# A change to a kernel

A Trainium2 kernel in raw Bass. Each change is traced through the code before it is run; then its result is given, and at the end why.

## The inputs

From the reference program:

~~~python
D_MODEL = 1024
BATCH = 1
SEQ = 512
DEPTH = 2
CHUNK = 64
Q_BLOCK = 128
D_MIX = D_MODEL
SSD_WIDTH = D_MIX // 2
SSD_HEAD_DIM = 64
SSD_HEADS = SSD_WIDTH // SSD_HEAD_DIM
SSD_GROUPS = 2
SSD_HPG = SSD_HEADS // SSD_GROUPS
SSD_STATE = 128
SSD_CONV = 4
SSD_CONV_DIM = SSD_WIDTH + 2 * SSD_GROUPS * SSD_STATE
SSD_IN = SSD_WIDTH + SSD_CONV_DIM + SSD_HEADS
FOX_WIDTH = D_MIX // 4
FOX_HEAD_DIM = 64
FOX_HEADS = FOX_WIDTH // FOX_HEAD_DIM
FOX_IN = 3 * FOX_WIDTH + FOX_HEADS
SCONV_WIDTH = D_MIX - SSD_WIDTH - FOX_WIDTH
SCONV_K = 3
SCONV_IN = 3 * SCONV_WIDTH
D_IN_PROJ = SSD_IN + FOX_IN + SCONV_IN
D_FF = 2816
ALPHA = (2 * DEPTH) ** 0.25
BETA = (8 * DEPTH) ** -0.25
LN_EPS = 1e-5
RMS_EPS = 1e-5
N_SUB = 3
_first_inputs = first_inputs
_narrow_inputs = first_inputs
GRID_W = 64
CTX_LEN = 256
N_MIXERS = 2
GQA_HEADS = 16
GQA_KV_HEADS = 4
GQA_GROUP = GQA_HEADS // GQA_KV_HEADS
GQA_HEAD_DIM = D_MODEL // GQA_HEADS
MLA_HEADS = 16
MLA_Q_RANK = (3 * D_MODEL) // 8
def setup_inputs(seed=0):
    out = dict(first_inputs(seed))
    for name, value in second_inputs(seed + 1).items():
        if name != "x":
            out[name + "_2"] = value
    return out
def setup_inputs(seed=0):
    import zlib
    import numpy as np
    out = dict(_drawn_inputs(seed))
    spreads = {}
    factors = {'fox_f_bias': 4.432,
     'ctx_2': 4.912,
     'gqa_q_norm_2': 8.0,
     'gqa_k_norm_2': 8.0,
     'mla_q_norm_2': 8.0,
     'mla_kv_norm_2': 8.0}
    for name, (base, spread) in spreads.items():
        noise = np.random.default_rng([zlib.crc32(name.encode()), seed]).standard_normal(out[name].shape)
        drawn = base * np.exp(spread * noise) if base else spread * noise
        out[name] = __import__('jax').numpy.asarray(drawn.astype(out[name].dtype))
    for name, factor in factors.items():
        out[name] = (out[name] * factor).astype(out[name].dtype)
    return out
~~~

## The kernel

This version passes the check below. Parts that the changes do not touch are left out, as marked.

~~~python
from contextlib import ExitStack
import concourse.bass as bass
from concourse import mybir
F32 = mybir.dt.float32
F32R = mybir.dt.float32r
ALU = mybir.AluOpType
ACT = mybir.ActivationFunctionType
AX_X = mybir.AxisListType.X
P = 128
D = 1024
DC = D // P
SEQ = 512
CTX = 256
KEYS = SEQ + CTX
HALF = 256
NT_OF = {"lat": SEQ, "ctx": CTX}
# ... lines 17 to 23 left out
SLOT = 2048
RAW = 4
UNROLL = 4
# ... lines 27 to 29 left out
FOX_H, HD = 4, 64
XBC, Z, FQ, FK, CG, XIN, BG = 0, 8, 12, 14, 16, 18, 20
NPROJ = 22
NEG = -1e30
GQA_KV = 4
HEADS = 16
ROPE = 32
QC, KVC = 3, 2
MOD = 24
ADA_UNITS = MOD // 2
# ... lines 40 to 43 left out
        self.streams, self.src, self.row, self.dst = streams, src, row, dst
# ... lines 45 to 47 left out
        self.events = 1 if evac == "gateup" else self.tiles
        self.nbuf = 4 if row or (self.tiles >= 2 and len(streams) == 1) else 2
        self.norm = None
# ... lines 51 to 54 left out
        self.lo, self.hi, self.m, self.u0, self.a0, self.p0 = lo, hi, m, u0, a0, p0
class Part:
    def __init__(self, st, c0, idx, nidx):
        self.st, self.c0, self.idx, self.nidx = st, c0, idx, nidx
        self.cs = slice(c0, c0 + HALF)
class Norm:
    def __init__(self, name, eps, m, streams=("lat",)):
        self.name, self.eps, self.m, self.streams = name, eps, m, streams
        self.prev = self.next = None
        self.parts, self.side = [], {}
def schedule():
    both = ("lat", "ctx")
# ... lines 67 to 121 left out
    parts = ADA_UNITS * ada_parts(0)
# ... lines 123 to 125 left out
    events = 4
    side = {"lat": 0, "ctx": 0}
    n_parts = n_normed = 0
    for j, item in enumerate(sched):
# ... lines 130 to 134 left out
        if item[0] in ("norm", "ctx_in"):
# ... lines 136 to 147 left out
    for item in sched:
        if item[0] in ("norm", "ctx_in"):
# ... lines 150 to 172 left out
    first = 0
# ... lines 174 to 177 left out
        first = full * UNROLL
# ... lines 179 to 184 left out
        yield a, b, next((seg for seg in ln.ada if seg.lo + shift <= a < seg.hi + shift), None)
def at(i, n=1):
# ... lines 187 to 214 left out
def build(nc, t_in, out):
    sched = schedule()
    unit_tiles = number(sched)
    cols, n_params = param_table()
    with ExitStack() as ctx:
        arena_bytes = 212800
        arena = ctx.enter_context(nc.sbuf_tensor("arena", [P, arena_bytes // 4], F32))
        base = 16512
        used = {}
        def place(name, shape, dt, offset):
            size = 4
            for d in shape[1:]:
                size *= d
            used[name] = (offset, offset + size)
            assert offset + size <= arena_bytes, (name, offset + size)
            return nc.alloc_sbuf_tensor_at(name, shape, dt, offset=base + offset)
        def after(*names):
            return (max(used[n][1] for n in names) + 31) // 32 * 32
        def sem(name):
            return ctx.enter_context(nc.semaphore(name))
# ... lines 235 to 237 left out
        raw = place("raw", [P, RAW, SLOT], F32, after("h_lo"))
        w_hi = place("w_hi", [P, 2, SLOT], F32R, after("raw"))
        w_lo = place("w_lo", [P, 2, SLOT], F32R, after("w_hi"))
        par = place("par", [P, n_params], F32, after("w_lo"))
# ... lines 242 to 246 left out
        blocks = place("blocks", [P, P], F32, after("negmask"))
        swaps = place("swaps", [P, 2, P], F32, after("blocks"))
# ... lines 249 to 253 left out
        eps_t = place("eps_t", [P, 3], F32, after("aff_ctx"))
# ... lines 255 to 260 left out
        kept = place("kept", [P, 2 * MOD], F32, arena_bytes - 8 * MOD)
        A = after("hc_lo")
# ... lines 263 to 279 left out
        for st in ("lat", "ctx"):
# ... lines 281 to 306 left out
        q_t = place("q_t", [P, DC, KEYS], F32, A)
        k_t = place("k_t", [P, 2, KEYS], F32, after("q_t"))
        gv = place("gv", [P, 6, GQA_KV * HD], F32, after("k_t"))
# ... lines 310 to 319 stand in the diff
        gprob = place("gprob", [P, 4, KEYS], F32, used["gp"][0])
        assert after("gprob") <= used["gcos"][0]
# ... lines 322 to 327 stand in the diff
        kpe = place("kpe", [P, KEYS], F32, after("mv"))
        mcos = place("mcos", [P, 2, SEQ], F32, after("kpe"))
        mp = place("mp", [P, 2, KEYS], F32, ctx0)
# ... lines 331 to 359 left out
        ps = ctx.enter_context(nc.psum_tensor("ps", [P, 8, SEQ], F32))
        B_SUM, B_SQ, B_ADA = (4, 6, 4), 5, 7
# ... lines 362 to 367 left out
        NT = NT_OF
        COL0 = {"lat": 0, "ctx": SEQ}
        def pc(name, i=0, n=1):
            return par[:, cols[name][0] + i:cols[name][0] + i + n]
        def operand(ln, st):
            if ln.src == "hid":
                return HID[st] if ln.name.startswith("mlp") else (hid_hi, hid_lo)
            if ln.src == "ckvn":
                return ckvn_hi[:, :, COL0[st]:COL0[st] + NT[st]], ckvn_lo[:, :, COL0[st]:COL0[st] + NT[st]]
            return {"h": H[st], "cqn": (cqn_hi, cqn_lo)}[ln.src]
# ... lines 378 to 394 left out
            return 2 if part.c0 else tile_bank(ln, DC - 1, "lat") if len(ln.streams) > 1 else 3
        def tile_bank(ln, tile, st):
            return tile % ln.nbuf + (2 if st == "ctx" else 0)
        s_par = sem("params_loaded")
        s_x = sem("x_loaded")
        s_rope = sem("rope_tables_loaded")
# ... lines 401 to 405 left out
        s_wlo = sem("weights_split")
        s_tile = sem("tile_ready")
        s_part = sem("ada_partial_products")
        s_ada = sem("ada_unit_used")
        s_asum = sem("ada_unit_summed")
        s_keep = sem("ada_sums_kept")
        s_evac = sem("tile_evacuated")
# ... lines 413 to 469 left out
        n_sq = sem("norm_squared")
        n_ms = sem("norm_mean_squares")
        n_sd = sem("norm_deviations")
# ... lines 473 to 478 stand in the diff
        t_hh = sem("att_head_rounded")
# ... lines 480 to 501 left out
        def flat(bank):
            return ps[:, bank:bank + 2, :].rearrange("p a t -> p (a t)")[:, 0:KEYS]
        B_PT, B_OUT, NPT, NPROB = 4, 6, 3, 4
# ... lines 505 to 525 left out
        gqa = Attention("gqa", None, [("lat", 0, 0, 6), ("lat", 256, 0, 6), ("ctx", 512, 4, 2)], gprob, (gp_hi, gp_lo),
                        (gv_hi, gv_lo), 9)
        mla = Attention("mla", gqa, [("lat", 0, 0, 6), ("lat", 256, 0, 6)], mprob, (mp_hi, mp_lo), (mv_hi, mv_lo), 9)
        ATT = {"gqa": gqa, "mla": mla}
        KEPT = {"gqa": 7, "mla": 9}
        MK_HI, MK_LO = (3, 2), (1, 0)
        def half(s):
            return slice((s % 2) * HD, (s % 2 + 1) * HD)
        def pair(s):
# ... lines 535 to 541 stand in the diff
                self.hid = 0
                self.h_chunks = 0
                self.nsq = self.nms = self.nout = self.rope = 0
# ... lines 545 to 575 left out
        def _(eng):
# ... lines 577 to 582 left out
            for item in sched:
# ... lines 584 to 615 left out
                if item[0] == "lin" and item[1].name == "mix_out_1":
                    ln = item[1]
                    eng.wait_ge(s_tile, ln.t0 + 1)
                    eng.dma_start(x_ctx[:, :, :], t_in["ctxT"].rearrange("(c p) t -> p c t", p=P)).then_inc(s_x, 16)
# ... lines 620 to 630 stand in the diff
                    for s in range(HEADS):
                        r, slot = half(s), s % 2
                        if s >= 2:
                            eng.wait_ge(t_s, mla.scored(s - 2))
# ... lines 635 to 638 left out
                        eng.wait_ge(t_hl, mla.h0 + 2 * pair(s) + 2)
                        eng.dma_start(mks[r, MK_HI[slot], :].bitcast(F32), mk_hi[r, :].bitcast(F32)).then_inc(t_op[slot], 16)
                        eng.dma_start(mks[r, MK_LO[slot], :].bitcast(F32), mk_lo[r, pair(s), :].bitcast(F32))\
                           .then_inc(t_op[slot], 16)
# ... lines 643 to 649 stand in the diff
                    eng.wait_ge(s_tile, item[1].t0 + 1)
                    eng.dma_start(mcos[:, :, :], t_in["rope_mla"]).then_inc(s_rope, 16)
            for part in sched[-1][1].parts:
# ... lines 653 to 658 left out
        def _(eng):
# ... lines 660 to 707 left out
            def modulated(norm):
                eng.wait_ge(s_vec, w.vec + (7 if norm.name else 3) * len(norm.streams))
                for part in norm.parts:
                    x, h32 = X[part.st], sq_h[part.st]
                    g, b, _, _ = affine(norm, part.st)
                    for k in range(DC):
                        if norm.name:
# ... lines 715 to 722 stand in the diff
                        eng.wait_ge(s_n32, DC * part.idx + k + 1)
                        if norm.name:
                            _, _, g, b = affine(norm, part.st)
                            eng.tensor_scalar(x[:, k, part.cs], x[:, k, part.cs], g[:, k:k + 1], b[:, k:k + 1], ALU.mult,
# ... lines 727 to 732 stand in the diff
                    if kind == "gqa":
                        eng.wait_ge(t_hh, a.h0 + p + 1)
                        eng.tensor_tensor(gq_lo[:, p, :], q_t[:, p, :], gq_hi[:, :].bitcast(F32), ALU.subtract)\
# ... lines 736 to 757 left out
            for j, item in enumerate(sched):
                if item[0] in ("norm", "ctx_in"):
                    if item[0] == "norm":
                        first_sums(item[1])
# ... lines 762 to 768 stand in the diff
                    eng.wait_ge(m_sp, NSP * (w.mixer + 1))
                    for it in range(8):
# ... lines 771 to 773 left out
                        eng.tensor_copy(ss["ab"][:, :, :], a_row[:, c, 4 * g:4 * g + 4].unsqueeze(2)
# ... lines 775 to 781 stand in the diff
                    attention("mla")
        N_CONST = 5 + 3 + 4 + 2
        @block.scalar
        def _(eng):
# ... lines 786 to 790 left out
            def round_weights(ln, i, it, pos):
                slot = (ln.g0 + pos) % 2
                raw_ready(eng, slot, ln.g0 + pos, it)
                eng.activation(w_hi[:, slot, 0:ln.width], raw[:, slot, 0:ln.width], ACT.Copy).then_inc(s_whi, 1)
# ... lines 795 to 803 left out
                    eng.activation(gate_t[:, pos % 2, 0:SEQ], ps[:, tile_bank(ln, 2 * pos, "lat"), :], ACT.Silu)\
# ... lines 805 to 851 left out
            def linear(ln, following):
                if len(ln.streams) > 1 and ln.n > 1:
                    return both_streams(ln, following)
                lag = min(2, ln.n)
                for lo, hi, _ in runs(ln, 2, lag, ln.n):
                    for it, u, i in steps(eng, lo, hi):
                        eng.wait_ge(s_tile, (i - 2) * ln.tiles + (ln.t0 + ln.tiles))
                        round_weights(ln, i, it, lo + u)
                        evacuate(ln, i - 2, it, lo + u - 2)
                finish(ln, lag, following)
                if ln.evac in ("gateup", "relu2"):
                    w.hid += ln.n * ln.events
# ... lines 864 to 970 left out
            def mixer(l):
# ... lines 972 to 1029 left out
                for t in range(DC):
                    eng.wait_ge(src[t][1], src[t][2])
# ... lines 1032 to 1049 stand in the diff
                for t in range(KVC):
                    eng.activation(msq[:, t, :], ckv[:, t, :], ACT.Square).then_inc(n_sq, 1)
                for t in range(QC):
                    eng.activation(msq[:, KVC + t, 0:SEQ], cq[:, t, :], ACT.Square).then_inc(n_sq, 1)
# ... lines 1054 to 1066 left out
                w.nout += QC + KVC + 2
                w.rope += 1
# ... lines 1069 to 1076 stand in the diff
                            eng.wait_ge(t_op[slot], a.op0 + (32 if kind == "gqa" else 96) * p)
# ... lines 1078 to 1083 stand in the diff
                def round_k(p):
# ... lines 1085 to 1095 stand in the diff
                else:
                    eng.activation(qpe_hi[:, :, :], qpe[:, :, :], ACT.Copy).then_inc(t_sh, 1)
# ... lines 1098 to 1145 left out
            for j, item in enumerate(sched):
# ... lines 1147 to 1151 left out
                elif item[0] == "lin":
                    if not preceded(j):
# ... lines 1154 to 1166 stand in the diff
                elif item[0] == "mla":
                    w.rope += 4
                    attention("mla")
        @block.tensor
        def _(eng):
# ... lines 1172 to 1182 left out
            def passes(out, hi_w, lo_w, hi_x, lo_x, first, last):
                eng.matmul(out, lo_w, hi_x, start=first, stop=False, skip_group_check=True)
                eng.matmul(out, hi_w, lo_x, start=False, stop=False, skip_group_check=True)
                return eng.matmul(out, hi_w, hi_x, start=False, stop=last, skip_group_check=True)
# ... lines 1187 to 1205 left out
            def close(norm, j):
# ... lines 1207 to 1212 left out
                eng.matmul(ps[:, B_SUM[j], 0:HALF], ones[:, :], X[part.st][:, DC - 1, c], start=False, stop=True,
                           skip_group_check=True).then_inc(s_total, 1)
# ... lines 1215 to 1221 stand in the diff
                    if ln.name in ("gqa_o", "mla_o"):
# ... lines 1223 to 1239 left out
                    def pair(u, p, k, qs=(0, 1)):
                        for q in qs:
                            mm = part_mm(u, q, p, k, tile_bank(ln, u * ln.tpu + q, p.st))
                            if p is parts[-1] and k == DC - 1:
                                mm.then_inc(s_tile, 1)
# ... lines 1245 to 1347 left out
                if norm:
# ... lines 1349 to 1354 stand in the diff
                        main(1, 1)
# ... lines 1356 to 1373 left out
            def mixer(l):
# ... lines 1375 to 1459 left out
                for g in range(2):
# ... lines 1461 to 1463 left out
                    mm.then_inc(m_ms, 1)
                w.mixer += 1
# ... lines 1466 to 1489 stand in the diff
                for c0, n, bank in ((0, SEQ, 0), (SEQ, CTX, 1)):
# ... lines 1491 to 1510 left out
            def attention(kind):
                a = ATT[kind]
                (vh, vl), (ph, pl) = a.v, a.p
                n = len(a.units)
# ... lines 1515 to 1521 stand in the diff
                def scores(i, t):
                    if i >= n:
                        return
                    s, _, q0, kb0, nkb = a.units[i]
# ... lines 1526 to 1531 stand in the diff
                    for c in range(0, nkb * P, SEQ):
# ... lines 1533 to 1540 stand in the diff
                            mm = passes(o, mqs_hi[r, s % 2, qs], mqs_lo[r, s % 2, qs], mks[r, MK_HI[s % 2], ks],
                                        mks[r, MK_LO[s % 2], ks], True, True)
                    mm.then_inc(t_s, 1)
# ... lines 1544 to 1588 left out
            for j, item in enumerate(sched):
# ... lines 1590 to 1595 left out
                elif item[0] == "lin":
# ... lines 1597 to 1610 stand in the diff
                elif item[0] == "mla":
                    rope_mla()
                    eng.wait_ge(r_out, 3 * w.rope)
                    attention("mla")
        @block.vector
        def _(eng):
# ... lines 1617 to 1621 left out
            def split_weights(ln, i, it, pos):
                slot = (ln.g0 + pos) % 2
                eng.wait_ge(s_whi, i + (ln.g0 + 1))
                eng.tensor_tensor(w_lo[:, slot, 0:ln.width], raw[:, slot, 0:ln.width],
                                  w_hi[:, slot, 0:ln.width].bitcast(F32), ALU.subtract).then_inc(s_wlo, 1)
# ... lines 1627 to 1660 left out
                    eng.tensor_tensor(val_t[:, pos % 2, 0:SEQ], ps[:, tile_bank(ln, 2 * pos + 1, "lat"), :],
                                      gate_t[:, pos % 2, 0:SEQ], ALU.mult).then_inc(s_evac, 1)
# ... lines 1663 to 1740 left out
            def linear(ln, following):
                lag = min(2, ln.n)
                eng.wait_ge(s_evac, ln.e0)
                if ln.evac == "resid":
                    eng.wait_ge(s_xa, DC * w.parts)
                if len(ln.streams) > 1 and ln.n > 1:
                    both_streams(ln, following)
                else:
                    for lo, hi, seg in runs(ln, 2, lag, ln.n):
                        for it, u, i in steps(eng, lo, hi):
                            split_weights(ln, i, it, lo + u)
                            evacuate(ln, i - 2, it, lo + u - 2)
                            ada(seg, i - 2, it, lo + u - 2)
                    finish(ln, lag, following)
                w.events = ln.e0 + ln.n * ln.events + ln.extra
                if ln.evac in ("gateup", "relu2"):
                    w.hid += ln.n * ln.events
# ... lines 1758 to 1833 left out
            def inverse(norm, j):
                part = norm.parts[j]
                r = rstd[part.st][:, part.cs]
                eng.wait_ge(s_sd, part.nidx + 1)
                eng.reciprocal(r, r).then_inc(s_rstd, 1)
# ... lines 1839 to 1889 left out
                def tile(m):
                    eng.wait_ge(s_tile, ln.t0 + m + 1)
                    if m == 6:
                        eng.wait_ge(s_cent, w.cent + 4 * len(norm.streams))
                    for st in ln.streams:
                        x = X[st][:, m, :]
                        a = eng.scalar_tensor_tensor(x, ps[:, tile_bank(ln, m, st), 0:NT[st]],
                                                     MODT[st][:, ln.gate[st], 2 * DC + m:2 * DC + m + 1], x, ALU.mult,
                                                     ALU.add)
                    a.then_inc(s_evac, 1)
                    if m == 2 and norm.next:
                        vectors_of(norm)
                    elif m == 4:
                        eng.wait_ge(s_evac, tile_evac(norm, 3))
                        shifted(norm, (0, 1))
                    elif m == 5:
                        eng.wait_ge(s_evac, tile_evac(norm, 5))
                        shifted(norm, (2, 3))
                        shifted_sums(norm, 5)
                    elif m == 6:
                        shifted_sums(norm, 6)
# ... lines 1911 to 2127 left out
            def rotate(x, tab, tmp, b, r):
                eng.wait_ge(r_sw, r + 1)
                eng.tensor_tensor(tmp, ps[:, 4 + b, :], tab[:, 1, :], ALU.mult).then_inc(r_out, 1)
# ... lines 2131 to 2150 stand in the diff
                o = w.nout
                for p, (x, n, width, gain) in enumerate(((ckv, KVC, KEYS, "mkv_norm"), (cq, QC, SEQ, "mq_norm"))):
                    r = msd[:, p, 0:width]
                    eng.wait_ge(n_sd, w.nms + p + 1)
# ... lines 2155 to 2169 left out
            def rope_mla():
                eng.wait_ge(s_evac, w.events)
                for j in range(4):
                    if j >= 2:
                        eng.wait_ge(r_out, 3 * (w.rope + j - 1))
                    rotate(qpe[:, j, :], mcos, mp[:, j % 2, 0:SEQ], j % 2, w.rope + j)
# ... lines 2176 to 2194 stand in the diff
                        r = rope_rows(s)
                        eng.wait_ge(t_sh, a.sh0 + s + 2)
# ... lines 2197 to 2205 left out
                def reciprocal(i, t):
                    k = 2 * (a.u0 + i) + t
                    eng.wait_ge(t_p, k + 1)
                    r = psumr[:, k % 8:k % 8 + 1]
                    eng.reciprocal(r, r).then_inc(t_rc, 1)
# ... lines 2211 to 2245 left out
            for j, item in enumerate(sched):
# ... lines 2247 to 2250 left out
                elif item[0] == "lin":
                    if not preceded(j):
# ... lines 2253 to 2264 stand in the diff
                elif item[0] == "mla":
# ... lines 2266 to 2312 left out
    t["gqa_q"] = tiles(wq.reshape(D, HEADS, HD)[:, order].reshape(D, D), DC, 2)
    t["gqa_k"] = tiles(wk, DC, 2)
# ... lines 2315 to 2335 left out
        swap = np.zeros((P, P), np.float32)
# ... lines 2337 to 2342 left out
    par = np.zeros((P, n), np.float32)
# ... lines 2344 to 2366 left out
    put("q_norm", np.tile(a["gqa_q_norm_2"][0], 2))
    put("k_norm", np.tile(a["gqa_k_norm_2"][0], 2))
# ... lines 2369 to 2377 left out
~~~

## The check

Each version is built for the chip and then run in the instruction-level simulator with its race detector on. The run must end, and the outputs must be finite and agree with the reference within bounds. A version can fail by a data race, a semaphore race, a deadlock, NaN or inf, wrong values, a read of memory that it has not written, or a refusal by the build. The simulator fills memory that was never written with NaN and refuses most reads of bytes that still belong to an earlier tile. The race detector takes semaphore waits and drains, with what follows from them, as order. Queue order serves between TensorE's matmuls and transposes, except in the row-tile case below; on another engine it does not order a compute instruction's write after an earlier compute instruction's read, whatever the distance. It also counts as data races, when nothing orders them, two engines on one PSUM bank and 32-partition quadrant, reads included; two matmuls from different row tiles of one tiling mode into one bank and quadrant; and two Pool instructions in which different Q7 cores both read or both write the same 16 partitions, the cores being counted from each operand's start partition. A wait on an engine's compute instruction covers its earlier compute instructions. Most reads of SBUF or PSUM bytes last written under another tensor's name are refused, padding included.

## Change 1, to the kernel above

~~~diff
--- before.py
+++ after.py
@@ -310,10 +310,25 @@
         gp = place("gp", [P, 2, KEYS], F32, after("gv"))
         gpt = place("gpt", [P, 2, KEYS], F32, after("gp"))
         gcos = place("gcos", [P, 2, SEQ], F32, after("gpt"))
-        gks_hi = place("gks_hi", [P, GQA_KV, KEYS], F32R, used["w_hi"][0])
-        gks_lo = place("gks_lo", [P, GQA_KV, KEYS], F32R, after("gks_hi"))
-        gqs = place("gqs", [P, 2, KEYS], F32R, after("gks_lo"))
-        assert after("gqs") <= used["par"][0]
+        lin_of = {item[1].name: item[1] for item in sched if item[0] == "lin"}
+        k_slot, v_slot = lin_of["gqa_k"].g0 % 2, lin_of["gqa_v"].g0 % 2
+        assert k_slot != v_slot
+        slabs = used["raw"][0] + 2 * 4 * SLOT
+        gks_hi = place("gks_hi", [P, GQA_KV, KEYS], F32R, slabs)
+        groot = place("groot", [P, KEYS], F32, after("gks_hi"))
+        gqs = [place("gqs_0", [P, KEYS], F32R, used["groot"][0]),
+               place("gqs_1", [P, KEYS], F32R, used["w_hi"][0] + 4 * SLOT * v_slot)]
+        assert after("gqs_0") <= used["w_hi"][0]
+        gks_lo = [place(f"gks_lo_{i}", [P, 2, KEYS], F32R, used[n][0] + 4 * SLOT * k_slot)
+                  for i, n in enumerate(("w_hi", "w_lo"))]
+        gsq = place("gsq", [P, 2, KEYS], F32, used["gp"][0])
+        kroot = place("kroot", [P, KEYS], F32, used["gsq"][0])
+        gxc = place("gxc", [P, 2, SEQ], F32, used["gpt"][0])
+        gsin = place("gsin", [P, SEQ], F32, after("gxc"))
+        gcosk = place("gcosk", [P, SEQ], F32, after("gcos"))
+        gsel = place("gsel", [P, DC * P], F32, after("gcosk"))
+        gswap = place("gswap", [P, 2, P], F32, after("gsel"))
+        gpick = place("gpick", [P, 2 * HEADS + 2], F32, after("gswap"))
         gq_lo = place("gq_lo", [P, DC, KEYS], F32R, used["q_t"][0])
         gv_hi = place("gv_hi", [P, 6, GQA_KV * HD], F32R, used["k_t"][0])
         gv_lo = place("gv_lo", [P, 6, GQA_KV * HD], F32R, used["gv"][0])
@@ -322,6 +337,7 @@
         gp_hi = place("gp_hi", [P, 3, SEQ], F32R, used["gcos"][0])
         gp_lo = place("gp_lo", [P, 3, SEQ], F32R, after("gp_hi"))
         gq_hi = place("gq_hi", [P, KEYS], F32R, after("gp_lo"))
+        assert after("gsin") <= used["gcos"][0] and after("gpick") <= used["gq_hi"][0]
         assert after("gq_hi") <= used["kept"][0]
         mk = place("mk", [P, DC, KEYS], F32, A)
         mv = place("mv", [P, 6, D], F32, after("mk"))
@@ -473,6 +489,16 @@
         n_out = sem("normed")
         r_sw = sem("rope_swapped")
         r_out = sem("rope_steps")
+        g_tab = sem("gqa_tables")
+        g_sq = sem("gqa_squared")
+        g_sw = sem("gqa_swapped")
+        g_ms = sem("gqa_mean_squares")
+        g_cos = sem("gqa_by_cosine")
+        g_rope = sem("gqa_rope_steps")
+        g_sd = sem("gqa_roots")
+        g_rc = sem("gqa_reciprocals")
+        g_bc = sem("gqa_reciprocals_spread")
+        g_out = sem("gqa_normed")
         t_sh = sem("att_shared_rounded")
         t_sl = sem("att_shared_split")
         t_z = sem("att_padding_zeroed")
@@ -535,7 +561,15 @@
             return s // 2
         def rope_rows(s):
             return slice(64, 96) if s % 2 == 0 else slice(0, 32)
-        GQA_JOBS = [(q_t, j, "q_norm") for j in range(DC)] + [(k_t, j, "k_norm") for j in range(2)]
+        NQ, NJ = DC, DC + 2
+        SPREAD = (0, 1, 2, 3, NQ, NQ + 1, 4, 5, 6, 7)
+        N_TAB = 10
+        lq, lk, lv = (lin_of[f"gqa_{x}"] for x in "qkv")
+        assert (lk.e0, lv.e0, lk.t0, lv.t0) == (lq.e0 + NQ, lq.e0 + NJ, lq.t0 + NQ, lq.t0 + NJ)
+        def job(j):
+            return (q_t[:, j, :], "q_norm") if j < NQ else (k_t[:, j - NQ, :], "k_norm")
+        def spread_bank(n):
+            return 6 if n % 2 else 2
         class Walk:
             def __init__(self):
                 self.mixer = 0
@@ -620,11 +654,15 @@
                 if item[0] == "gqa":
                     for s in range(HEADS):
                         eng.wait_ge(t_hl, gqa.h0 + pair(s) + 1)
-                        if s >= 2:
+                        if s == 0:
+                            eng.wait_ge(g_bc, NJ)
+                        elif s == 1:
+                            eng.wait_ge(s_tile, lv.t0 + lv.row)
+                        else:
                             eng.wait_ge(t_s, gqa.scored(s - 2))
-                        eng.dma_start(gqs[half(s), s % 2, :].bitcast(F32), gq_hi[half(s), :].bitcast(F32))\
+                        eng.dma_start(gqs[s % 2][half(s), :].bitcast(F32), gq_hi[half(s), :].bitcast(F32))\
                            .then_inc(t_op[s % 2], 16)
-                        eng.dma_start(gqs[half(s + 1), s % 2, :].bitcast(F32), gq_lo[half(s), pair(s), :].bitcast(F32))\
+                        eng.dma_start(gqs[s % 2][half(s + 1), :].bitcast(F32), gq_lo[half(s), pair(s), :].bitcast(F32))\
                            .then_inc(t_op[s % 2], 16)
                 if item[0] == "mla":
                     eng.wait_ge(t_sl, mla.sh0 + 1)
@@ -643,7 +681,7 @@
                         eng.dma_start(mqs_hi[r, slot, :].bitcast(F32), mq_hi[r, :].bitcast(F32)).then_inc(t_op[slot], 16)
                         eng.dma_start(mqs_lo[r, slot, :].bitcast(F32), mq_lo[r, pair(s), :].bitcast(F32))\
                            .then_inc(t_op[slot], 16)
-                if item[0] == "lin" and item[1].name == "gqa_k":
+                if item[0] == "lin" and item[1].name == "gqa_q":
                     eng.wait_ge(s_tile, item[1].t0 + 1)
                     eng.dma_start(gcos[:, :, :], t_in["rope_gqa"]).then_inc(s_rope, 16)
                 if item[0] == "lin" and item[1].name == "mla_cq":
@@ -715,8 +753,8 @@
                             eng.wait_ge(s_v, len(GROUPS) * part.nidx + GROUP_OF[k] + 1)
                         eng.tensor_scalar(h32[:, k, part.cs], x[:, k, part.cs], g[:, k:k + 1], b[:, k:k + 1], ALU.mult,
                                           ALU.add).then_inc(s_n32, 1)
-            def next_x(norm):
-                for part in norm.parts:
+            def next_x(norm, parts=None):
+                for part in parts or norm.parts:
                     x = X[part.st]
                     for k in range(DC):
                         eng.wait_ge(s_nhi, DC * part.idx + k + 1)
@@ -727,6 +765,43 @@
                                               ALU.add).then_inc(s_xa, 1)
                         else:
                             eng.tensor_scalar(x[:, k, part.cs], x[:, k, part.cs], ALPHA, None, ALU.mult).then_inc(s_xa, 1)
+            def gqa_rope(norm):
+                n = [0]
+                def table(ins):
+                    ins.then_inc(g_tab, 1)
+                    n[0] += 1
+                def by_cosine(j):
+                    x, _ = job(j)
+                    eng.wait_ge(s_evac, lq.e0 + j + 1)
+                    if j >= 2:
+                        eng.wait_ge(g_rope, 2 * (j - 1))
+                    eng.tensor_tensor(gxc[:, j % 2, :], x[:, 0:SEQ], gcos[:, 0, :] if j < NQ else gcosk[:, :], ALU.mult)\
+                       .then_inc(g_cos, 1)
+                eng.wait_ge(s_rope, 16)
+                table(eng.tensor_scalar(gswap[:, 0, :], swaps[:, 0, :], pc("q_norm"), None, ALU.mult))
+                table(eng.memset(gpick[:, :], 0.0))
+                table(eng.tensor_scalar(gcosk[:, :], gcos[:, 0, :], pc("k_norm"), None, ALU.mult))
+                for b in range(2):
+                    eng.wait_ge(g_tab, n[0])
+                    table(eng.memset(gpick[b * HD:(b + 1) * HD, HEADS + b:HEADS + b + 1], 1.0))
+                eng.wait_ge(g_tab, n[0])
+                table(eng.tensor_scalar(gcos[:, 0, :], gcos[:, 0, :], pc("q_norm"), None, ALU.mult))
+                table(eng.tensor_scalar(gswap[:, 1, :], swaps[:, 0, :], pc("k_norm"), None, ALU.mult))
+                eng.wait_ge(g_tab, n[0])
+                table(eng.memset(gsel[0:HEADS, :], 1.0))
+                for step, first in ((1, 0), (-1, HD - 1)):
+                    eng.wait_ge(g_tab, n[0])
+                    table(eng.affine_select(out=gsel[0:HEADS, :], in_=gsel[0:HEADS, :], compare_op=ALU.is_ge, fill=0.0,
+                                            base=first, pattern=[[step, DC * P]], channel_multiplier=-step * HD))
+                assert n[0] == N_TAB
+                eng.wait_ge(g_tab, n[0])
+                by_cosine(0)
+                by_cosine(1)
+                for j, part in enumerate(norm.parts):
+                    by_cosine(2 + j)
+                    next_x(norm, [part])
+                for j in range(2 + len(norm.parts), NJ):
+                    by_cosine(j)
             def attention(kind):
                 a = ATT[kind]
                 def split_q(p):
@@ -762,7 +837,10 @@
                         square_sums(item[1])
                     if item[1].m is not None:
                         modulated(item[1])
-                        next_x(item[1])
+                        if item[1].next is lq:
+                            gqa_rope(item[1])
+                        else:
+                            next_x(item[1])
                     w.norm_done(item[1])
                 elif item[0] == "mixer":
                     b = 8 * w.mixer
@@ -775,7 +853,6 @@
                                         .broadcast_to([P, 4, P])).then_inc(m_ab, 1)
                     w.mixer += 1
                 elif item[0] == "gqa":
-                    w.rope += len(GQA_JOBS)
                     attention("gqa")
                 elif item[0] == "mla":
                     w.rope += 5
@@ -1032,18 +1109,27 @@
                     eng.activation(h_hi[:, t, :], src[t][0], ACT.Copy).then_inc(s_hhi, 1)
                 w.h_chunks += DC
                 w.mixer += 1
-            def norm_gqa():
-                eng.wait_ge(s_evac, w.events)
-                for j, (x, t, _) in enumerate(GQA_JOBS):
-                    b = j % 2
+            def gqa_projections():
+                def square(j):
+                    x, _ = job(j)
+                    eng.wait_ge(s_evac, lq.e0 + j + 1)
                     if j >= 2:
-                        eng.wait_ge(r_out, 3 * (w.rope + j - 1))
-                    eng.activation(gp[:, b, :], x[:, t, :], ACT.Square).then_inc(n_sq, 1)
-                    eng.wait_ge(n_ms, w.nms + j + 1)
-                    eng.activation(gpt[:, b, :], flat(2 * b), ACT.Sqrt, scale=1.0 / HD, bias=eps_t[:, 2:3])\
-                       .then_inc(n_sd, 1)
-                n = len(GQA_JOBS)
-                w.nsq, w.nms, w.nout, w.rope = w.nsq + n, w.nms + n, w.nout + 2 * n, w.rope + n
+                        eng.wait_ge(g_ms, j - 1)
+                    eng.activation(gsq[:, j % 2, :], x, ACT.Square).then_inc(g_sq, 1)
+                def root(out, n, jobs):
+                    eng.wait_ge(g_ms, jobs)
+                    eng.activation(out[0:n, :], flat(4)[0:n, :], ACT.Sqrt, scale=1.0 / HD, bias=eps_t[0:n, 2:3])\
+                       .then_inc(g_sd, 1)
+                after = [(lq, 2), (lq, 3), (lk, 0), (lv, 0)]
+                for j in range(NJ):
+                    if j % 2 and j // 2 < len(after):
+                        ln, i = after[j // 2]
+                        eng.wait_ge(s_tile, lq.t0 + j + 1)
+                        round_weights(ln, i, 0, i)
+                    square(j)
+                    if j == NQ:
+                        root(groot, HEADS, NQ)
+                root(kroot, GQA_KV, NJ)
             def norm_mla():
                 eng.wait_ge(s_evac, w.events)
                 eng.wait_ge(s_xa, DC * w.parts)
@@ -1069,8 +1155,9 @@
                 w.h_chunks += QC + KVC
             def attention(kind):
                 a = ATT[kind]
-                eng.wait_ge(s_evac, w.events)
-                eng.wait_ge(r_out, 3 * w.rope)
+                if kind == "mla":
+                    eng.wait_ge(s_evac, w.events)
+                    eng.wait_ge(r_out, 3 * w.rope)
                 def moved(p):
                     if p:
                         for slot in range(2):
@@ -1078,6 +1165,7 @@
                 def round_q(p):
                     moved(p)
                     if kind == "gqa":
+                        eng.wait_ge(g_out, NJ if p else 1)
                         eng.activation(gq_hi[:, :], q_t[:, p, :], ACT.Copy).then_inc(t_hh, 1)
                     else:
                         eng.activation(mq_hi[:, :], mq[:, p, :], ACT.Copy).then_inc(t_hh, 1)
@@ -1085,11 +1173,13 @@
                     moved(p)
                     eng.activation(mk_hi[:, :], mk[:, p, :], ACT.Copy).then_inc(t_hh, 1)
                 if kind == "gqa":
+                    round_q(0)
                     for v in range(GQA_KV):
+                        eng.wait_ge(g_out, SPREAD.index(NQ + v // 2) + 1)
                         for r in (half(v), half(v + 1)):
                             eng.activation(gks_hi[r, v, :], k_t[half(v), v // 2, :], ACT.Copy, scale=HD ** -0.5)\
                                .then_inc(t_sh, 1)
-                    round_q(0)
+                    eng.wait_ge(s_evac, w.events)
                     eng.wait_ge(t_sh, a.sh0 + 8)
                     eng.wait_ge(t_sl, a.sh0 + 8)
                     eng.activation(gv_hi[:, :, :], gv[:, :, :], ACT.Copy).then_inc(t_sh, 1)
@@ -1154,13 +1244,14 @@
                         ahead(item[1])
                     if item[1].norm:
                         linear_then_norm(item[1])
-                    else:
+                    elif item[1] is lq:
+                        gqa_projections()
+                    elif item[1] not in (lk, lv):
                         linear(item[1], following_of(j))
                     w.events = item[1].e0 + item[1].n * item[1].events + item[1].extra
                 elif item[0] == "mixer":
                     mixer(item[1])
                 elif item[0] == "gqa":
-                    norm_gqa()
                     attention("gqa")
                 elif item[0] == "mla_norm":
                     norm_mla()
@@ -1215,7 +1306,7 @@
                 eng.wait_ge(s_sq7, part.nidx + 1)
                 eng.matmul(ps[:, B_SQ, 0:HALF], ones[:, :], squares_of(norm, part.st)[:, DC - 1, c], start=False,
                            stop=True, skip_group_check=True).then_inc(s_total2, 1)
-            def linear(ln, before, norm, before_it):
+            def linear(ln, before, norm, before_it, first_only=False):
                 if ln.src in ("cqn", "ckvn"):
                     eng.wait_ge(s_hlo, w.h_chunks)
                 def chunk_ready(n_st, k):
@@ -1349,6 +1440,8 @@
                     done = after_norm(norm, before_it, [j for j in range(1, len(norm.parts)) if norm.prev])
                 else:
                     main(0, 0, first=True)
+                if first_only:
+                    return
                 if before and before.ada:
                     ada_of(before, before.n - 2)
                     if ln.n > 1:
@@ -1466,24 +1559,74 @@
                 w.h_chunks += DC
             def swap(x, b, which):
                 eng.matmul(ps[:, 4 + b, :], swaps[:, which, :], x, start=True, stop=True).then_inc(r_sw, 1)
-            def norm_gqa():
-                def mean_square(j):
-                    b = j % 2
-                    eng.wait_ge(n_sq, w.nsq + j + 1)
-                    if j >= 2:
-                        eng.wait_ge(n_sd, w.nms + j - 1)
-                    eng.matmul(ps[:, 2 * b, :], blocks[:, :], gp[:, b, 0:SEQ], start=True, stop=True)
-                    eng.matmul(ps[:, 2 * b + 1, 0:CTX], blocks[:, :], gp[:, b, SEQ:], start=True, stop=True)\
-                       .then_inc(n_ms, 1)
-                n = len(GQA_JOBS)
-                eng.wait_ge(s_evac, w.events)
-                for j, (x, t, _) in enumerate(GQA_JOBS):
-                    mean_square(j)
-                    eng.wait_ge(n_out, w.nout + 2 * j + 2)
-                    if j >= 2:
-                        eng.wait_ge(r_out, 3 * (w.rope + j - 1))
-                    swap(x[:, t, 0:SEQ], j % 2, 0)
-                w.nsq, w.nms, w.nout, w.rope = w.nsq + n, w.nms + n, w.nout + 2 * n, w.rope + n
+            def gqa_projections():
+                def tile(ln, u, q):
+                    j = ln.t0 - lq.t0 + 2 * u + q
+                    slot = (ln.g0 + u) % 2
+                    eng.wait_ge(s_wlo, ln.g0 + u + 1)
+                    eng.wait_ge(s_evac, lq.e0 + j - 1)
+                    for st in ln.streams:
+                        hi, lo = operand(ln, st)
+                        for k in range(DC):
+                            ws = slice((q * DC + k) * P, (q * DC + k + 1) * P)
+                            mm = passes(ps[:, tile_bank(ln, j, st), 0:NT[st]], w_hi[:, slot, ws], w_lo[:, slot, ws],
+                                        hi[:, k, 0:NT[st]], lo[:, k, 0:NT[st]], k == 0, k == DC - 1)
+                    mm.then_inc(s_tile, 1)
+                def rows_of_v(t):
+                    st, tt = ("lat", t) if t < SEQ // P else ("ctx", t - SEQ // P)
+                    hi, lo = operand(lv, st)
+                    eng.wait_ge(s_wlo, lv.g0 + 1)
+                    eng.wait_ge(s_evac, lv.e0 + t - 1)
+                    for k in range(DC):
+                        ws, xs = slice(k * lv.out, (k + 1) * lv.out), slice(tt * P, (tt + 1) * P)
+                        mm = passes(ps[:, t % 2, 0:lv.out], hi[:, k, xs], lo[:, k, xs], w_hi[:, v_slot, ws],
+                                    w_lo[:, v_slot, ws], k == 0, k == DC - 1)
+                    mm.then_inc(s_tile, 1)
+                def swap_and_square(j):
+                    x, _ = job(j)
+                    jj, n = (j, HEADS) if j < NQ else (j - NQ, GQA_KV)
+                    if j == 0:
+                        eng.wait_ge(g_tab, N_TAB)
+                    eng.wait_ge(s_evac, lq.e0 + j + 1)
+                    if j:
+                        eng.wait_ge(g_rope, 2 * j - 1)
+                    eng.matmul(ps[:, 6, :], gswap[:, int(j >= NQ), :], x[:, 0:SEQ], start=True, stop=True)\
+                       .then_inc(g_sw, 1)
+                    eng.wait_ge(g_sq, j + 1)
+                    if j == NQ:
+                        eng.wait_ge(g_sd, 1)
+                    pick, last = gpick[:, HEADS - 2 * jj:HEADS - 2 * jj + n], 2 * jj + 2 == n
+                    eng.matmul(ps[0:n, 4, :], pick, gsq[:, j % 2, 0:SEQ], start=(jj == 0), stop=last,
+                               skip_group_check=True)
+                    eng.matmul(ps[0:n, 5, 0:CTX], pick, gsq[:, j % 2, SEQ:], start=(jj == 0), stop=last,
+                               skip_group_check=True).then_inc(g_ms, 1)
+                def spread(n):
+                    j, b = SPREAD[n], spread_bank(n)
+                    jj, heads, r = (j, HEADS, groot) if j < NQ else (j - NQ, GQA_KV, kroot)
+                    eng.wait_ge(g_rc, 1 if j < NQ else 2)
+                    if n == 0:
+                        eng.wait_ge(s_evac, lq.e0 + NJ)
+                    elif n == 1:
+                        eng.wait_ge(g_rope, 2 * NJ - 1)
+                        eng.wait_ge(s_keep, 1)
+                    else:
+                        eng.wait_ge(g_out, n - 1)
+                    sel = gsel[0:heads, jj * P:(jj + 1) * P]
+                    eng.matmul(ps[:, b, :], sel, r[0:heads, 0:SEQ], start=True, stop=True)
+                    eng.matmul(ps[:, b + 1, 0:CTX], sel, r[0:heads, SEQ:], start=True, stop=True).then_inc(g_bc, 1)
+                for u in range(1, lq.n + 1):
+                    ln, i = (lq, u) if u < lq.n else (lk, 0)
+                    for q in range(2):
+                        tile(ln, i, q)
+                        if u == 1 and q == 0:
+                            swap_and_square(0)
+                        swap_and_square(2 * u + q - 1)
+                rows_of_v(0)
+                swap_and_square(NJ - 1)
+                for t in range(1, lv.row):
+                    spread(2 * t - 2)
+                    spread(2 * t - 1)
+                    rows_of_v(t)
             def norm_mla():
                 eng.wait_ge(s_evac, w.events)
                 eng.wait_ge(n_sq, w.nsq + KVC)
@@ -1515,7 +1658,7 @@
                 def head_ready(s):
                     eng.wait_ge(t_op[s % 2], a.op0 + (32 if kind == "gqa" else 96) * (s // 2 + 1))
                     if kind == "gqa":
-                        eng.wait_ge(t_sl, a.sh0 + 2 * (s // 4 + 1))
+                        eng.wait_ge(t_sl, a.sh0 + 8)
                     else:
                         eng.wait_ge(t_sl, a.sh0 + 3)
                         eng.wait_ge(t_z, 4)
@@ -1526,6 +1669,9 @@
                     k = 2 * (a.u0 + i) + t
                     if i % a.per_head == 0 and t == 0:
                         head_ready(s)
+                    if i == 0 and kind == "gqa":
+                        eng.wait_ge(s_evac, lv.e0 + lv.row)
+                        eng.wait_ge(g_out, NJ)
                     if k >= 2:
                         eng.wait_ge(t_p, k - 1)
                     qs = slice(q0 + t * P, q0 + (t + 1) * P)
@@ -1533,8 +1679,8 @@
                         m = min(SEQ, nkb * P - c)
                         ks, o = slice(kb0 * P + c, kb0 * P + c + m), ps[:, 2 * (k % 2) + c // SEQ, 0:m]
                         if kind == "gqa":
-                            q, g = gqs[:, s % 2, qs], 2 * (s // 8) + s % 2
-                            eng.matmul(o, q, gks_lo[:, g, ks], start=True, stop=False, skip_group_check=True)
+                            q, g = gqs[s % 2][:, qs], 2 * (s // 8) + s % 2
+                            eng.matmul(o, q, gks_lo[g // 2][:, g % 2, ks], start=True, stop=False, skip_group_check=True)
                             mm = eng.matmul(o, q, gks_hi[:, g, ks], start=False, stop=True, skip_group_check=True)
                         else:
                             r = slice(0, HD + ROPE if s % 2 == 0 else P)
@@ -1597,14 +1743,17 @@
                     ln = item[1]
                     norm = sched[j - 1][1] if sched[j - 1][0] == "norm" else None
                     before_it = side if norm and len(ln.streams) > len(norm.streams) else []
-                    linear(ln, sched[j - 1][1] if sched[j - 1][0] == "lin" else None, norm, before_it)
+                    if ln is lq:
+                        linear(ln, None, norm, before_it, first_only=True)
+                        gqa_projections()
+                    elif ln not in (lk, lv):
+                        linear(ln, sched[j - 1][1] if sched[j - 1][0] == "lin" else None, norm, before_it)
                     if norm:
                         w.norm_done(norm)
                     w.events = ln.e0 + ln.n * ln.events + ln.extra
                 elif item[0] == "mixer":
                     mixer(item[1])
                 elif item[0] == "gqa":
-                    norm_gqa()
                     attention("gqa")
                 elif item[0] == "mla_norm":
                     norm_mla()
@@ -2131,20 +2280,78 @@
                 eng.tensor_tensor(x, x, tab[:, 0, :], ALU.mult).then_inc(r_out, 1)
                 eng.wait_ge(r_out, 3 * r + 2)
                 eng.tensor_tensor(x, x, tmp, ALU.add).then_inc(r_out, 1)
-            def norm_gqa():
-                eng.wait_ge(s_rope, 16)
-                eng.wait_ge(s_evac, w.events)
-                for j, (x, t, gain) in enumerate(GQA_JOBS):
-                    b, o = j % 2, w.nout + 2 * j
-                    eng.wait_ge(n_sd, w.nms + j + 1)
-                    eng.reciprocal(gpt[:, b, :], gpt[:, b, :]).then_inc(n_out, 1)
-                    eng.wait_ge(n_out, o + 1)
-                    eng.scalar_tensor_tensor(x[:, t, :], x[:, t, :], pc(gain), gpt[:, b, :], ALU.mult, ALU.mult)\
-                       .then_inc(n_out, 1)
-                    eng.wait_ge(n_out, o + 2)
-                    rotate(x[:, t, 0:SEQ], gcos, gp[:, b, 0:SEQ], b, w.rope + j)
-                n = len(GQA_JOBS)
-                w.nms, w.nout, w.rope = w.nms + n, w.nout + 2 * n, w.rope + n
+            def keep(kind):
+                m = KEPT[kind]
+                eng.wait_ge(s_asum, ADA_UNITS * (m + 1))
+                eng.tensor_copy(kept[:, :], ps[:, B_ADA, 48 * m:48 * m + 2 * MOD]).then_inc(s_keep, 1)
+            def split_keys(v):
+                for i, r in enumerate((half(v), half(v + 1))):
+                    eng.wait_ge(t_sh, gqa.sh0 + 2 * v + i + 1)
+                    eng.scalar_tensor_tensor(gks_lo[v // 2][r, v % 2, :], k_t[half(v), v // 2, :], HD ** -0.5,
+                                             gks_hi[r, v, :].bitcast(F32), ALU.mult, ALU.subtract).then_inc(t_sl, 1)
+            def gqa_projections():
+                def rotated(j):
+                    x, _ = job(j)
+                    eng.wait_ge(g_sw, j + 1)
+                    if j:
+                        eng.wait_ge(g_rope, 2 * j)
+                    eng.tensor_tensor(gsin[:, :], ps[:, 6, :], gcos[:, 1, :], ALU.mult).then_inc(g_rope, 1)
+                    eng.wait_ge(g_rope, 2 * j + 1)
+                    eng.wait_ge(g_cos, j + 1)
+                    eng.wait_ge(g_sq, j + 1)
+                    eng.tensor_tensor(x[:, 0:SEQ], gxc[:, j % 2, :], gsin[:, :], ALU.add).then_inc(g_rope, 1)
+                def inverse(r, n, i):
+                    eng.wait_ge(g_sd, i + 1)
+                    eng.reciprocal(r[0:n, :], r[0:n, :]).then_inc(g_rc, 1)
+                def normed(n):
+                    (x, gain), b = job(SPREAD[n]), spread_bank(n)
+                    eng.wait_ge(g_rope, 2 * SPREAD[n] + 2)
+                    eng.wait_ge(g_bc, n + 1)
+                    eng.tensor_tensor(x[:, 0:SEQ], x[:, 0:SEQ], ps[:, b, :], ALU.mult)
+                    eng.scalar_tensor_tensor(x[:, SEQ:], x[:, SEQ:], pc(gain), ps[:, b + 1, 0:CTX], ALU.mult, ALU.mult)\
+                       .then_inc(g_out, 1)
+                def rows_of_v(t):
+                    eng.wait_ge(s_tile, lv.t0 + t + 1)
+                    eng.tensor_copy(gv[:, t, :], ps[:, t % 2, 0:lv.out]).then_inc(s_evac, 1)
+                keep("gqa")
+                after = [(lq, 2), (lq, 3), (lk, 0), (lv, 0)]
+                for j in range(NJ):
+                    x, _ = job(j)
+                    eng.wait_ge(s_tile, lq.t0 + j + 1)
+                    for st in lq.streams:
+                        c = eng.tensor_copy(x[:, COL0[st]:COL0[st] + NT[st]], ps[:, tile_bank(lq, j, st), 0:NT[st]])
+                    c.then_inc(s_evac, 1)
+                    if j % 2 and j // 2 < len(after):
+                        ln, i = after[j // 2]
+                        split_weights(ln, i, 0, i)
+                    if j > 1:
+                        if j == 2:
+                            rotated(0)
+                        rotated(j - 1)
+                    if j == NQ:
+                        inverse(groot, HEADS, 0)
+                rows_of_v(0)
+                rotated(NJ - 1)
+                normed(0)
+                normed(1)
+                inverse(kroot, GQA_KV, 1)
+                rows_of_v(1)
+                normed(2)
+                normed(3)
+                rows_of_v(2)
+                normed(4)
+                normed(5)
+                split_keys(0)
+                rows_of_v(3)
+                normed(6)
+                normed(7)
+                split_keys(1)
+                split_keys(2)
+                rows_of_v(4)
+                normed(8)
+                normed(9)
+                split_keys(3)
+                rows_of_v(5)
             def norm_mla():
                 eng.wait_ge(s_rope, 32)
                 eng.wait_ge(s_evac, w.events)
@@ -2176,19 +2383,12 @@
                 w.rope += 4
             def attention(kind):
                 a = ATT[kind]
-                eng.wait_ge(s_asum, ADA_UNITS * (KEPT[kind] + 1))
-                eng.tensor_copy(kept[:, :], ps[:, B_ADA, 48 * KEPT[kind]:48 * KEPT[kind] + 2 * MOD]).then_inc(s_keep, 1)
-                eng.wait_ge(r_out, 3 * w.rope)
                 if kind == "gqa":
-                    for v in range(GQA_KV):
-                        eng.wait_ge(t_sh, a.sh0 + 2 * v + 1)
-                        for r in (half(v), half(v + 1)):
-                            eng.scalar_tensor_tensor(gks_lo[r, v, :], k_t[half(v), v // 2, :], HD ** -0.5,
-                                                     gks_hi[half(v), v, :].bitcast(F32), ALU.mult, ALU.subtract)\
-                               .then_inc(t_sl, 1)
                     eng.wait_ge(t_sh, a.sh0 + 9)
                     eng.tensor_tensor(gv_lo[:, :, :], gv[:, :, :], gv_hi[:, :, :].bitcast(F32), ALU.subtract).then_inc(t_sl, 1)
                 else:
+                    keep("mla")
+                    eng.wait_ge(r_out, 3 * w.rope)
                     eng.wait_ge(t_sh, a.sh0 + 1)
                     eng.tensor_tensor(qpe_lo[:, :, :], qpe[:, :, :], qpe_hi[:, :, :].bitcast(F32), ALU.subtract).then_inc(t_sl, 1)
                     for s in range(2):
@@ -2253,12 +2453,13 @@
                         ahead(item[1])
                     if item[1].norm:
                         linear_then_norm(item[1])
-                    else:
+                    elif item[1] is lq:
+                        gqa_projections()
+                    elif item[1] not in (lk, lv):
                         linear(item[1], following_of(j))
                 elif item[0] == "mixer":
                     mixer(item[1])
                 elif item[0] == "gqa":
-                    norm_gqa()
                     attention("gqa")
                 elif item[0] == "mla_norm":
                     norm_mla()
~~~

### Trace

1. Hunks in order.
- Layout: `gks_hi`, `groot`, `gqs_0` go to raw slots 2 and 3. `gqs_1` goes to the v slot of `w_hi`, and `gks_lo_0/1` to the k slot of `w_hi` and `w_lo`. `gsq`, `kroot`, `gxc`, `gsin`, `gcosk`, `gsel`, `gswap`, `gpick` are new.
- Semaphores: ten `g_*` names. Constants: `SPREAD`, `job`, `spread_bank` (2 or 6).
- Sync: new waits for head 0 and head 1 operands; the `gcos` load moves to `gqa_q`.
- Pool: `next_x` by part; `gqa_rope` builds tables and the cosine products.
- Scalar: `gqa_projections` (weight rounding, squares, two roots); attention waits on `g_out`.
- Tensor: `first_only`; tiles in banks 0 to 3, sums in 4 and 5, swap in 6, spreads in 2/3 and 6/7, v rows in 0/1.
- Vector: `keep`, `split_keys`, `gqa_projections`; the old key split in `attention` is removed.

2. Bytes. A raw slot is 8192 bytes. `gks_hi` is 4·768·4 = 12288 and `groot` is 3072, so 15360 of the 16384 bytes in slots 2 and 3 are used. Each `gks_lo_i` is 6144 in an 8192 slot. From `gcos`, 4096+2048+4096+1024+136 = 11400, below `gq_hi` at 12288. `gxc` plus `gsin` is 6144, exactly `gpt`. The new space fits.

3. Who else uses raw slots 2 and 3? Weight rounding reads `raw[:, slot, ...]` with slot `(ln.g0 + pos) % 2`, so only slots 0 and 1. The user of slots 2 and 3 and its loader are left out, so nothing is concluded there.

4. Pool tables. The increments are swap 1, pick 2, `gcosk` 3, two pick memsets 4 and 5, `gcos` 6, second swap 7, `gsel` 8, two selects 9 and 10, equal to `N_TAB`. Does `gcosk` read cosine after the gain multiply? The multiply waits for `g_tab` 5, so no. The second pick memset starts at partition 64, and the waits at 4 and 5 fence it against Pool cores counted from another start. `gsel` keeps c−64h ≥ 0 and 63+64h−c ≥ 0, that is c//64 = h, the head wanted.

5. Sums by head. `pick` starts at column 16−2jj, so the one at column 16+b lands in output row 2jj+b. For jj=7 the columns are 2 to 17; for jj=0, 16 to 31 of 34. Only jj=0 has `start`, and swaps go to bank 6, so the written-bits of banks 4 and 5 survive. The Trainium skill's PSUM page confines such a clear to one bank and the written quadrants. Job 8 restarts the banks after `g_sd` 1, when the root has read them.

6. Algebra: gain enters the cosine table and the swap matrix's input rows, and the context columns get `pc(gain)`. The per-head reciprocal is constant over a head's rows, so applying it after the rotation gives the same result.

7. First trips. The sync load waits for `lq.t0 + 1`, Pool raises `g_tab` to 10, and Tensor runs tile 2 then swap 0 and sum 0. Vector evacuates 2 and runs rotated(0), raising `g_rope` to 1 and 2, which frees swap 1 (wait 1). Rotated(1) then runs, and Tensor goes on to tile 3. Tile 3 needs evacuation count 2, already there. No cycle.

8. Weight slots. At j=1,3,5,7 the rounding waits for tile j, the last one of the unit in that slot, then writes units 2, 3, k and v. Vector has waited for the same tile before its `w_lo` write. Units 0 and 1 come from the earlier preparation. This holds.

9. Middle trip j=8: Vector evacuates 8, does rotated(7), then the reciprocal waits for `g_sd` 1. Scalar gets there through `g_ms` 8 from sum 7, which Tensor issues after tile 8. Tensor's sum 8 waits for that root, and nothing in the root waits for sum 8. The `gsq` buffer is reused after `g_ms` j−1, which covers job j−2.

10. Last trips. Spread 0 waits for evacuation 10 before bank 2. Spread 1 waits for `g_rope` 19, the last read of bank 6, and `s_keep` 1 for bank 7. Spread n waits for `g_out` n−1, which is normed(n−2) on the same pair. V row t waits for the evacuation of t−2 in bank t%2. The order across engines closes.

11. Reads of `groot` and `gqs_0` share bytes. The head 0 copy waits for `g_bc` 10, after the last spread. `gqs_1` waits for `lv.t0 + lv.row`, after the last v matmul. `gks_lo` is written after `g_out` 5, and Tensor issued spread 4 after all k tiles, so those weight reads are over.

12. Is `kroot` over `gsq[:, 0]` early? The root waits for `g_ms` 10, past sum 8, and its reads come later under its own name. `gprob` is written only after scores, behind all spreads on Tensor.

13. Key split operands. Old: `k_t[half(v), ...]` with `gks_hi[half(v), v, :]`, output rows `r`. Both inputs began on one partition even when the output was the other half. New: `for i, r in enumerate((half(v), half(v + 1)))` with `k_t[half(v), v // 2, :]` and `gks_hi[r, v, :].bitcast(F32)`. For v=0, i=0 both begin at partition 0. For v=0, i=1 the first begins at 0 and the second at 64; for v=1, i=1 they begin at 64 and 0.

14. Is that legal? Both are SBUF tensor inputs of one `scalar_tensor_tensor`; the scalar is an immediate. The skill's VectorE page says the compiler back end compares the start partitions of the SBUF inputs of this very instruction and refuses it with NCC_IBIR297 when they differ. It also names such inputs as one ingredient of a chip hang with a later Vector instruction. A semaphore cannot change operand placement: the added `2 * v + i + 1` wait orders the other half's copy and nothing more. Four instructions, one per v, have this form.

15. Other operands: `tensor_tensor(x, x, ps)` has one PSUM input. `gxc` and `gsin` both start at 0, the `gv` split starts at 0, and the Pool products start at 0. Scalar copying `k_t[half(v)]` to another half has one tensor input. Only step 13 is illegal.

16. Weighing. The loader of raw slots 2 and 3, the ada count behind `keep`, and what `norm.next` holds cannot be read and give no finding. Values in step 13 would match, since both halves of `gks_hi` hold the same rounded keys. The operand mismatch is fixed in the instruction and is met at build time, before any run, on every schedule. The forecast is a refusal by the build.

Verdict before the run: the build refuses it (chance of passing: 8 in 100).

### Result

The version passed the check. It also gave the right result on a Trainium2 chip.

## Why change 1 passed

A near version failed with a data race:

~~~text
RaceCondition: Serialization hazard (Pool instruction with Q7 core 0 writing SBUF partitions 64-79 then Pool instruction with Q7 core 4 writing SBUF partitions 64-79): the earlier instruction is Pool instruction #320 and engine Pool is only synchronized with Pool instructions through #318 when the current instruction issues; two Q7 cores both reading, or both writing, the same 16 SBUF partitions at the same time can corrupt data and hang the Pool engine (seen on trn2 hardware). Make the Pool engine wait for the earlier instruction's completion before it issues the current one.
Earlier instruction:
[cut]
~~~

From that version to this one:

~~~diff
--- before.py
+++ after.py
@@ -782,9 +782,11 @@
                 table(eng.memset(gpick[:, :], 0.0))
                 table(eng.tensor_scalar(gcosk[:, :], gcos[:, 0, :], pc("k_norm"), None, ALU.mult))
+                for b in range(2):
+                    eng.wait_ge(g_tab, n[0])
+                    table(eng.memset(gpick[b * HD:(b + 1) * HD, HEADS + b:HEADS + b + 1], 1.0))
                 eng.wait_ge(g_tab, n[0])
-                for b in range(2):
-                    table(eng.memset(gpick[b * HD:(b + 1) * HD, HEADS + b:HEADS + b + 1], 1.0))
                 table(eng.tensor_scalar(gcos[:, 0, :], gcos[:, 0, :], pc("q_norm"), None, ALU.mult))
                 table(eng.tensor_scalar(gswap[:, 1, :], swaps[:, 0, :], pc("k_norm"), None, ALU.mult))
+                eng.wait_ge(g_tab, n[0])
                 table(eng.memset(gsel[0:HEADS, :], 1.0))
                 for step, first in ((1, 0), (-1, HD - 1)):
@@ -793,4 +795,5 @@
                                             base=first, pattern=[[step, DC * P]], channel_multiplier=-step * HD))
                 assert n[0] == N_TAB
+                eng.wait_ge(g_tab, n[0])
                 by_cosine(0)
                 by_cosine(1)
@@ -1667,4 +1670,7 @@
                     if i % a.per_head == 0 and t == 0:
                         head_ready(s)
+                    if i == 0 and kind == "gqa":
+                        eng.wait_ge(s_evac, lv.e0 + lv.row)
+                        eng.wait_ge(g_out, NJ)
                     if k >= 2:
                         eng.wait_ge(t_p, k - 1)
~~~

The version most easily breaks in Pool's table building. The second pass of `table(eng.memset(gpick[b * HD:(b + 1) * HD, ...], 1.0))` starts at partition 64, so Q7 core 0 writes partitions 64-79. The next instruction, the `gcos` multiply, starts at partition 0, so core 4 writes 64-79. The two write different tensors, yet the hazard is about cores and partitions. The rule comes from the message and the check.

The near version had one wait at 3 before both memsets and none between them and the `gcos` multiply. That fits "only synchronized through #318", likely `gcosk`, with #320 likely the second memset. The passing version waits at 3 and 4 inside the loop, then at 5 before the multiply; the wait at 5 closes the reported pair. The wait at 4, right before the second memset, covers `gcosk` too, as the wait at 3 already did in the near version.

A second risk is PSUM bank 1. `split_keys(3)` precedes `rows_of_v(5)` on Vector, so `t_sl` at `a.sh0 + 8` does not cover the copy from bank `5 % 2`. Unit 0 has 6 key blocks, so its first scores write banks 0 and 1. `eng.wait_ge(s_evac, lv.e0 + lv.row)` orders them. Its absence alone: not run.

The trace in hindsight. The forecast was wrong. Step 14 went wrong: it took the skill's statement that unequal start partitions in `scalar_tensor_tensor` are refused with NCC_IBIR297 as certain for this build. The build accepted them and the chip gave the right result, so page and result disagree here. Step 15's closing claim that step 13 is illegal, and step 16's forecast of a refusal on every schedule, repeat that error.

Step 14 also cited the page's hang without applying its condition. After the split of v=0 and of v=2, the output quadrant changes back to 0 in `rows_of_v`, which is held. After v=1, the first SBUF input changes quadrant. After v=3, `rows_of_v(5)` has one PSUM input and so no second SBUF read, and the `gv_lo` subtraction is held by its first input. By that model none hangs.

Step 4 was right: the wait at 4 fences the second memset against everything before it, `gcosk` included, and the wait at 5 fences it against the multiply. Step 10 closed the order without comparing the last v copy in bank 1 with the first scores; the `s_evac` wait in `scores` shows it.

To carry over. When Pool work on a partition-64 slice is placed between full-partition Pool instructions, check for a completion wait on both sides even if the tensors differ. When Vector inputs start in different quadrants, work through the page's hang condition instead of stopping at its refusal.
